# A change to a kernel

A Trainium2 kernel in Tile. Each change is traced through the code before it is run; then its result is given, and at the end why.

## The inputs

From the reference program:

~~~python
D_MODEL = 1024
BATCH = 1
SEQ = 512
DEPTH = 2
GRID_W = 64
CTX_LEN = 256
HEAD_DIM = 64
ATTN_DIM = D_MODEL // 2
N_Q_HEADS = ATTN_DIM // HEAD_DIM
N_KV_HEADS = N_Q_HEADS // 4
Q_PER_KV = N_Q_HEADS // N_KV_HEADS
KV_DIM = N_KV_HEADS * HEAD_DIM
GMLP_DIM = D_MODEL - ATTN_DIM
GMLP_GROUP_DIM = 128
N_GMLP_GROUPS = GMLP_DIM // GMLP_GROUP_DIM
CHUNK = 128
MIX_DIM = ATTN_DIM + GMLP_DIM
IN_DIM = ATTN_DIM + 2 * KV_DIM + 2 * GMLP_DIM
FF_DIM = 4 * D_MODEL
Q_BLOCK = 128
ROPE_THETA = 10000.0
EPS = 1e-6
N_MOD = 6
kernel_name = "hybrid_gmlp_gqa_prefix_dit"
_drawn_inputs = setup_inputs
def setup_inputs(seed: int = 0) -> dict:
    key = jax.random.key(seed)
    ks = jax.random.split(key, 17)
    f32 = jnp.float32
    nrm = lambda k, shape, s: (jax.random.normal(k, shape, f32) * s)
    gain = lambda k, shape: 1.0 + 0.02 * jax.random.normal(k, shape, f32)
    return {
        "x": nrm(ks[0], (BATCH, SEQ, D_MODEL), 1.0),
        "c": nrm(ks[1], (BATCH, D_MODEL), 1.0),
        "ctx": nrm(ks[2], (BATCH, CTX_LEN, D_MODEL), 1.0),
        "c_ctx": nrm(ks[3], (D_MODEL,), 1.0),
        "w_mod": nrm(ks[4], (DEPTH, D_MODEL, N_MOD * D_MODEL), D_MODEL ** -0.5),
        "b_mod": nrm(ks[5], (DEPTH, N_MOD * D_MODEL), 0.02),
        "norm1_g": gain(ks[6], (DEPTH, D_MODEL)),
        "w_in": nrm(ks[7], (DEPTH, D_MODEL, IN_DIM), D_MODEL ** -0.5),
        "q_norm_g": gain(ks[8], (DEPTH, HEAD_DIM)),
        "k_norm_g": gain(ks[9], (DEPTH, HEAD_DIM)),
        "gmlp_norm_g": gain(ks[10], (DEPTH, GMLP_DIM)),
        "w_spatial": nrm(ks[11], (DEPTH, N_GMLP_GROUPS, CHUNK, CHUNK), CHUNK ** -0.5),
        "b_spatial": gain(ks[12], (DEPTH, N_GMLP_GROUPS, CHUNK)),
        "w_out": nrm(ks[13], (DEPTH, MIX_DIM, D_MODEL), MIX_DIM ** -0.5),
        "norm2_g": gain(ks[14], (DEPTH, D_MODEL)),
        "w_ff1": nrm(ks[15], (DEPTH, D_MODEL, FF_DIM), D_MODEL ** -0.5),
        "w_ff2": nrm(ks[16], (DEPTH, FF_DIM, D_MODEL), FF_DIM ** -0.5),
    }
def setup_inputs(seed=0):
    import zlib
    import numpy as np
    out = dict(_drawn_inputs(seed))
    spreads = {}
    factors = {'ctx': 3.367,
     'norm1_g': 4.145,
     'q_norm_g': 8.0,
     'k_norm_g': 8.0,
     'gmlp_norm_g': 7.095,
     'b_spatial': 7.271,
     'norm2_g': 2.863}
    for name, (base, spread) in spreads.items():
        noise = np.random.default_rng([zlib.crc32(name.encode()), seed]).standard_normal(out[name].shape)
        drawn = base * np.exp(spread * noise) if base else spread * noise
        out[name] = __import__('jax').numpy.asarray(drawn.astype(out[name].dtype))
    for name, factor in factors.items():
        out[name] = (out[name] * factor).astype(out[name].dtype)
    return out
~~~

## The kernel

This version passes the check below. Parts that the changes do not touch are left out, as marked.

~~~python
from contextlib import ExitStack, nullcontext
import numpy as np
import concourse.bass as bass
import concourse.tile as tile
from concourse import mybir
from concourse._compat import with_exitstack
F32 = mybir.dt.float32
F32R = mybir.dt.float32r
I32 = mybir.dt.int32
AF = mybir.ActivationFunctionType
ALU = mybir.AluOpType
AX = mybir.AxisListType
D = 1024
KT = 8
SEQ = 512
CTX = 256
T = SEQ + CTX
DEPTH = 2
HD = 64
EPS = 1e-6
GELU_A = 0.044715
GELU_S = GELU_A * float(np.sqrt(2.0 / np.pi))
PK1 = {"c": (0, 8), "cc": (8, 16), "bmod": (16, 112), "ng": (112, 144), "gn": (144, 152), "ident": (152, 280), "sel": (280, 312)}
PK2 = {"qg": (0, 64), "kg": (64, 128), "bs": (128, 640)}
LATE = (3, None)
PAR = {"KF": 1, "XO": 1, "MS": 3, "KB": 6, "S0": 200.0, "S2": 1.0, "BK": 1, "CS": 0, "S1": 2400.0, "NS": 2, "CX": 0,
       "FM0": 'DA', "FM1": '', "FC": 7, "MP": [0, 1], "YC": [0, 1], "YK": [0], "RM": {}, "WP": ['out1', 'out0'],
# ... lines 28 to 34 stand in the diff
    return lambda: left.pop()() if left else None
class Flow:
    def __init__(self):
        self.vt = 0.0
        self.todo = []
        self.n = 0
        self.fillers = []
        self.busy = False
    def defer(self, delay, fn):
        self.n += 1
        self.todo.append((self.vt + delay, self.n, fn))
        self.todo.sort(key=lambda e: e[:2])
    def tick(self, ns=0.0):
        self.vt += ns
        if self.busy:
            return
        self.busy = True
        while self.todo and self.todo[0][0] <= self.vt:
            self.todo.pop(0)[2]()
        self.busy = False
    def fill(self, until):
        while self.vt < until:
# ... lines 57 to 66 left out
            self.tick()
    def fill0(self, until):
        while self.vt < until:
            self.vt = max(self.vt, min([until] + [e[0] for e in self.todo]))
            self.tick()
    def step(self):
        while self.fillers:
            try:
                if next(self.fillers[0]) != "wait":
                    break
                return
            except StopIteration:
                self.fillers.pop(0)
        self.tick()
    def drain(self):
        while self.todo:
            self.fill(self.todo[0][0] + 1e-6)
    def run_fillers(self):
        while self.fillers:
# ... lines 86 to 97 stand in the diff
        else:
            o += tok(l, 0)
# ... lines 100 to 108 stand in the diff
            o += mod(4) + mod(5)
            rest = mod(6) + mod(7) + mod(8) + mod(9) + mod(10) + mod(11)
            n = 0
            for c in FILL0:
                if c == "m":
                    o.append(rest.pop(0))
                elif c == "o":
                    if n % 4 == 0:
                        o.append(("out", 0, 0, n // 4))
# ... lines 118 to 123 left out
        for ch in range(8):
            if ch < 7:
                o.append(("ff1", l, ch * 4 + 4))
# ... lines 127 to 131 left out
def trunk(ctx: ExitStack, tc: tile.TileContext, xT, pk1, pk2, rope, wsT, w_mod, w_tok, w_u, w_out, w_ff1, w_ff2, outT):
    nc = tc.nc
    vec, act, pe, pool_e = nc.vector, nc.scalar, nc.tensor, nc.gpsimd
    fl = Flow()
    const = ctx.enter_context(tc.tile_pool(name="const", bufs=1))
    units = ctx.enter_context(tc.tile_pool(name="units", bufs=1))
    ring = ctx.enter_context(tc.tile_pool(name="ring", bufs=1))
    tmp = ctx.enter_context(tc.tile_pool(name="tmp", bufs=1))
    psum = ctx.enter_context(tc.tile_pool(name="psum", bufs=1, space=bass.MemoryType.PSUM))
    seq = [0]
    def nm(s):
        seq[0] += 1
        return f"{s}_{seq[0]}"
    def unit(tag, shape, dt=F32R):
        return units.tile(shape, dt, tag=tag, name=nm(tag))
    def tw(shape, dt=F32):
        return tmp.tile(shape, dt, tag="w", name=nm("w"), bufs=3)
    def tsm(shape, dt=F32):
        return tmp.tile(shape, dt, tag="s", name=nm("s"), bufs=3)
    def tk(shape, dt=F32R):
        return tmp.tile(shape, dt, tag="k", name=nm("k"), bufs=1)
    def small(n, dt=F32, tag="m", bufs=9):
        return tmp.tile([128, n], dt, tag=tag, name=nm(tag), bufs=bufs)
    def pa():
        return psum.tile([128, 1024], F32, tag="a", name=nm("pa"), bufs=2)
    def pb(shape=(128, 512)):
        return psum.tile(list(shape), F32, tag="b", name=nm("pb"), bufs=2)
    def pt(shape=(128, 512)):
        return psum.tile(list(shape), F32, tag="t", name=nm("pt"), bufs=2)
    def mm(out, a, b, start, stop, n):
        pe.matmul(out, a, b, start=start, stop=stop)
        fl.vt += max(n / 2.4, 113.0) + 3.0
    def split(hi, lo, src, eng=None):
        act.copy(hi, src)
        (eng or vec).tensor_tensor(out=lo, in0=src, in1=hi.bitcast(F32), op=ALU.subtract)
    order = block_order()
# ... lines 168 to 174 stand in the diff
            split(*held.pop(0))
    def pump():
        while state["live"] < RING and state["pos"] < len(order):
            key = order[state["pos"]]
            if key == ("ctx",):
                for i in range(4):
                    nc.sync.dma_start(X[i][:, :, SEQ:T], xT[i][:, :, SEQ:T])
                state["pos"] += 1
                continue
            src = dram[key[0]]
            for i in key[1:]:
                src = src[i]
            early = EARLY[state["pos"]] if state["pos"] < len(EARLY) else None
            if early:
                raw = unit(early, [128, 1024], F32)
            elif key[0] == "mod":
                two = [ring.tile([128, 1024], F32, tag=t, name=nm(t), bufs=RING) for t in ("hi", "lo")]
                for i in range(2):
                    nc.sync.dma_start(two[i], w_mod[0, key[2], key[3] + i])
                ready.append((key, *two))
                state["pos"] += 1
                state["live"] += 1
                continue
            else:
                raw = ring.tile([128, 1024], F32, tag="raw", name=nm("raw"), bufs=2)
            nc.sync.dma_start(raw, src)
            if key[0] == "mod":
                ready.append((key, raw, None))
                state["pos"] += 1
                continue
            hi = ring.tile([128, 1024], F32R, tag="hi", name=nm("hi"), bufs=RING)
            lo = ring.tile([128, 1024], F32R, tag="lo", name=nm("lo"), bufs=RING)
# ... lines 207 to 217 left out
    def take(*key):
        if not ready:
            settle()
        k, hi, lo = ready.pop(0)
        assert k == key, (k, key)
        return hi, lo
    def release(n=1):
        state["freed"] += n
        fl.defer(PAR["REL"], settle)
# ... lines 227 to 235 left out
        vec.tensor_tensor(out=t, in0=y, in1=y, op=ALU.mult)
        vec.scalar_tensor_tensor(out=t, in0=t, scalar=-0.703952253, in1=v, op0=ALU.mult, op1=ALU.mult)
        vec.scalar_tensor_tensor(out=y, in0=t, scalar=1.681914091, in1=y, op0=ALU.add, op1=ALU.mult)
        vec.tensor_tensor(out=t, in0=y, in1=y, op=ALU.mult)
        vec.tensor_tensor(out=r, in0=t, in1=v, op=ALU.mult)
        vec.tensor_scalar(t, r, 0.375, -1.25, op0=ALU.mult, op1=ALU.add)
        vec.tensor_tensor(out=t, in0=t, in1=r, op=ALU.mult)
        vec.scalar_tensor_tensor(out=y, in0=t, scalar=1.875, in1=y, op0=ALU.add, op1=ALU.mult)
# ... lines 244 to 246 left out
    P1 = lambda k: c1[:, PK1[k][0]:PK1[k][1]]
    ident = P1("ident")
    ones = const.tile([128, 128], F32, name="ones")
# ... lines 250 to 252 left out
    X = [unit(f"X{i}", [128, 2, T], F32) for i in range(4)]
# ... lines 254 to 259 left out
    vec.scalar_tensor_tensor(out=sc, in0=sc, scalar=1.0, in1=cin, op0=ALU.add, op1=ALU.mult)
# ... lines 261 to 265 left out
    def mod_chunk(l, j, lag=1200.0):
        ps = pb()
        ns = PAR["NS"] if j < 4 else 4
        rows = ns * 32
        for kb in range(0, 4, ns // 2):
# ... lines 271 to 292 left out
    def mod_wide(l):
        raw = tk([128, 2, 512], F32)
# ... lines 295 to 299 left out
        for j in range(12):
            conds = range(2 if j < 4 else 1)
            acc = unit("C1", [128, 2, 512], F32)
# ... lines 303 to 334 left out
    def mod_store(l, j, src, nc_=2):
        b0 = PK1["bmod"][0] + l * 48 + j * 4
        vec.tensor_tensor(out=modT[l][:, j * 4:j * 4 + 4, 0:nc_], in0=src, in1=c1[:, b0:b0 + 4].unsqueeze(2).broadcast_to([128, 4, nc_]), op=ALU.add)
        if j // 2 in (1, 4):
            w, k0 = (0 if j // 2 == 1 else 1), (j % 2) * 4
            g0 = PK1["ng"][0] + (l * 2 + w) * 8 + k0
            vec.scalar_tensor_tensor(out=Amod[l][w][:, k0:k0 + 4, 0:nc_], in0=modT[l][:, j * 4:j * 4 + 4, 0:nc_], scalar=1.0,
                                     in1=c1[:, g0:g0 + 4].unsqueeze(2).broadcast_to([128, 4, nc_]), op0=ALU.add, op1=ALU.mult)
    cx = kv0 = None
    ET = mybir.EngineType
    EN = {"D": ET.DVE, "P": ET.PE, "A": ET.Activation, "G": ET.Pool}
# ... lines 346 to 348 left out
    def run(gen):
        for _ in gen:
            fl.tick()
    class Norm:
        def __init__(self, l, w, off, n, cond):
            self.l, self.w, self.off, self.n, self.cond = l, w, off, n, cond
            self.acc = None
            self.tagn = 1 << (2 * l + w)
        def step(self, k):
            off, n = self.off, self.n
            if k == 0:
                tg = "acc0" if off == 0 else "acc1"
                self.acc = tmp.tile([128, n], F32, tag=tg, name=nm(tg), bufs=1)
                act.activation(self.acc, xk(0)[:, off:off + n], AF.Square)
                return
            sq = (tw if self is cx and PAR['SQ'] else tsm)([128, n])
# ... lines 365 to 377 stand in the diff
            r = rsqrt(v, o, self.l)
            o = 0
            for a in every:
                a.diag(r[:, o:o + a.n // 128])
                o += a.n // 128
        def diag(self, r):
            nt = self.n // 128
# ... lines 385 to 390 left out
        def apply(self, h, ks=range(KT), between=None):
            l, w, off, n, cond = self.l, self.w, self.off, self.n, self.cond
            B = lambda k: modT[l][:, w * 24 + k, cond:cond + 1]
            def low(k, t):
                (pool_e if k % 2 < PAR['LP'].get('%d%d%d' % (l, w, off // 256), 0) else vec).scalar_tensor_tensor(out=h[k][:, 1, off:off + n], in0=t, scalar=B(k), in1=h[k][:, 0, off:off + n].bitcast(F32), op0=ALU.add, op1=ALU.subtract)
            last = None
            for k in ks:
                t = tsm([128, n])
                vec.scalar_tensor_tensor(out=t, in0=xk(k)[:, off:off + n], scalar=Amod[l][w][:, k, cond:cond + 1], in1=self.bc[:, 0:n], op0=ALU.mult, op1=ALU.mult)
                act.activation(h[k][:, 0, off:off + n], t, AF.Identity, bias=B(k))
# ... lines 401 to 406 left out
        def finish_later(self, h, d1=None):
            def one():
                self.sums()
                fl.defer(d1 or PAR["N1%d%d" % (self.l, self.w)], two)
            def two():
                self.bcast()
                self.apply(h)
            fl.defer(PAR["N0%d%d" % (self.l, self.w)], one)
# ... lines 415 to 421 stand in the diff
            if k // 4 not in self.wb:
                self.wb[k // 4] = take(*self.key, k // 4)
            hi, lo = self.wb[k // 4]
            c = slice((k % 4) * 256, (k % 4 + 1) * 256)
            hk = self.h[k]
            return lambda ts: ((hk[:, 0, ts], hi[:, c]), (hk[:, 0, ts], lo[:, c]), (hk[:, 1, ts], hi[:, c]))
        def bank(self, tp):
            ps = (pt if self.early else pb)((128, 2, 256))
            self.left -= 1
            for t in range(2):
                ts = slice((tp * 2 + t) * 128, (tp * 2 + t + 1) * 128)
                for k in range(KT):
                    for i, (a, b) in enumerate(self.passes(k)(ts)):
                        mm(ps[:, t, :], a, b, k == 0 and i == 0, k == KT - 1 and i == 2, 256)
                    if k % 4 == 3:
                        if self.left == 0 and t == 1:
                            release()
                        fl.tick()
            self.sink(tp, ps)
            fl.tick()
        def wide(self, ks=range(KT)):
            if 0 in ks:
                self.left -= 2
                self.ps = [pa().rearrange("p (t n) -> p t n", t=2) for _ in range(2)]
            for k in ks:
                for t in range(4):
                    ts = slice(t * 128, t * 128 + 128)
                    for i, (a, b) in enumerate(self.passes(k)(ts)):
                        mm(self.ps[t // 2][:, t % 2, 0:256], a, b, k == 0 and i == 0, k == KT - 1 and i == 2, 256)
                fl.tick()
# ... lines 452 to 457 stand in the diff
        for whi, wlo, rhi, rlo in pairs:
            for a, b in ((whi, rhi), (whi, rlo), (wlo, rhi)):
                mm(dst, a, b[:, off:off + n], i == 0, i == tot - 1, n)
                i += 1
    def w8(wb, R):
        whi, wlo = wb
        return [(whi[:, k * 128:k * 128 + 128], wlo[:, k * 128:k * 128 + 128], R[k][:, 0, :], R[k][:, 1, :]) for k in range(KT)]
    def w4(wb, m, R):
        whi, wlo = wb
        o = (m % 2) * 128
        return [(whi[:, k * 256 + o:k * 256 + o + 128], wlo[:, k * 256 + o:k * 256 + o + 128], R[k][:, 0, :], R[k][:, 1, :]) for k in range(4)]
    def consts(l):
        k2 = const.tile([128, 640], F32, tag="k2", name=nm("k2"))
        nc.scalar.dma_start(k2, pk2[l])
        P2 = lambda k: k2[:, PK2[k][0]:PK2[k][1]]
        cs = tw([128, 2, 4, 32])
        nc.scalar.dma_start(cs, rope)
        G = const.tile([128, 2, 2, 4, 64], F32, tag="G", name=nm("G"))
# ... lines 476 to 482 left out
        wr = ring.tile([128, 512], F32, tag="raw", name=nm("raw"), bufs=2)
# ... lines 484 to 491 left out
    def layer(l, h, nxt, K, kv=None, kv0=0):
        last = l == DEPTH - 1
        TQ = SEQ if last else T
        NP = TQ // 256
        dense = DENSE[l]
        nd, dn = len(dense), dense[0][1]
        P2, G, ws, gnh = K
# ... lines 499 to 501 left out
        Q = []
        def qk(ps4, tp, nh, which):
            sq = tsm([128, 2, nh, 64])
            act.activation(sq, ps4, AF.Square)
            ss = small(2 * nh)
            vec.tensor_reduce(out=ss.rearrange("p (a b) -> p a b", b=nh), in_=sq, axis=AX.X, op=ALU.add)
            t1 = tw([128, 2, nh, 64])
            if tp < 2:
                bcast = lambda a: a.unsqueeze(2).broadcast_to([128, 2, nh, a.shape[-1]])
                vec.tensor_tensor(out=t1, in0=ps4, in1=bcast(G[:, which, 0, tp * 2:tp * 2 + 2, :]), op=ALU.mult)
                t2 = tsm([128, 2, nh, 64])
                for hf in range(2):
                    o, i = slice(hf * 32, hf * 32 + 32), slice(32 - hf * 32, 64 - hf * 32)
                    vec.tensor_tensor(out=t2[:, :, :, o], in0=ps4[:, :, :, i], in1=bcast(G[:, which, 1, tp * 2:tp * 2 + 2, o]), op=ALU.mult)
                (pool_e if l in PAR['R1'] else vec).tensor_tensor(out=t1, in0=t1, in1=t2, op=ALU.add)
            else:
                g = P2(("qg", "kg")[which]).unsqueeze(1).unsqueeze(1).broadcast_to([128, 2, nh, 64])
                vec.tensor_tensor(out=t1, in0=ps4, in1=g, op=ALU.mult)
            vec.tensor_scalar(ss, ss, 1.0 / HD, EPS, op0=ALU.mult, op1=ALU.add)
            r = rsqrt(ss, 2 * nh, l)
            (pool_e if l in PAR['R2'] else vec).tensor_tensor(out=t1, in0=t1, in1=r.rearrange("p (a b) -> p a b", b=nh).unsqueeze(3).broadcast_to([128, 2, nh, 64]), op=ALU.mult)
            return t1
        def stack(t1, nh, which):
            stk = tk([128, 2, nh, 192 if which else 128])
            act.copy(stk[:, :, :, 0:64], t1)
            (pool_e if l in PAR['SK'] else vec).tensor_tensor(out=stk[:, :, :, 64:128], in0=t1, in1=stk[:, :, :, 0:64].bitcast(F32), op=ALU.subtract)
            if which:
                act.copy(stk[:, :, :, 128:192], t1)
            return stk
        def turn(stk, tp, plan):
            for dst, hs in plan:
                p = pt()
                for i, (hh, c0) in enumerate(hs):
                    for t in range(2):
                        o = i * 256 + t * 128
                        pe.transpose(p[:, o:o + 128], stk[:, t, hh, c0:c0 + 128].bitcast(F32), ident)
# ... lines 538 to 544 stand in the diff
                stk = stack(t1, nh, which)
                late.append(once(lambda: turn(stk, tp, plan)))
                fl.defer(PAR["TURN%d" % l], late[0])
# ... lines 548 to 554 stand in the diff
            vps = ps[:, :, 128:256].rearrange("p t (h d) -> p t h d", d=64)
            vd = V[:, tp * 2:tp * 2 + 2]
# ... lines 557 to 576 stand in the diff
        with region('kv%d' % l):
            kv.wide(range(kv0, KT))
        U = [unit(f"C{i}", [128, 2, T], F32) for i in range(2)]
        def gelu2(dst, src, shape):
            t = tsm(shape)
            act.activation(t, src, AF.Square)
            vec.scalar_tensor_tensor(out=t, in0=t, scalar=1.0 / GELU_A, in1=src, op0=ALU.add, op1=ALU.mult)
            act.activation(t, t, AF.Tanh, scale=GELU_S)
            if dst is None:
                dst = t
            vec.scalar_tensor_tensor(out=dst, in0=t, scalar=1.0, in1=src, op0=ALU.add, op1=ALU.mult)
            return dst
        upart = {}
        def u_part(m, part):
            off, n = ((0, SEQ), (SEQ, CTX))[part]
            if part == 0:
                upart[m] = take("u", l, m)
            ps = (pt if PAR["BK"] == 2 and m and not part else pb)()[:, 0:n]
            fm_mms(ps, w8(upart[m], h), off, n)
            if part:
                release()
            fl.tick()
            gelu2(U[m // 2][:, m % 2, off:off + n], ps, [128, n])
        def u_tile(m):
            wb = take("u", l, m)
            ps = pb() if nd == 1 and m < 2 else pa()
            for i, (off, n) in enumerate(dense):
                fm_mms(ps[:, i * 512:i * 512 + n], w8(wb, h), off, n)
                if i == nd - 1:
                    release()
                fl.tick()
                u, src = U[m // 2][:, m % 2, off:off + n], ps[:, i * 512:i * 512 + n]
                if m == LATE[l]:
                    v = gelu2(None, src, [128, n])
                    pool_e.tensor_tensor(out=u, in0=v, in1=u, op=ALU.mult)
# ... lines 612 to 620 stand in the diff
                    vec.bn_stats(out=st[:, i, :], in_=v[:, i * 128:i * 128 + 128])
                    vec.bn_aggr(out=mv[:, i, :], in_=st[:, i, :])
                ve = small(4)
                vec.tensor_scalar(ve, mv[:, :, 1], 4 * EPS, None, op0=ALU.add)
# ... lines 625 to 633 stand in the diff
                    mx = pt((128, 2, 256))
                    for g in range(2):
                        for t in range(2):
                            c = slice(t * 256 + g * 128, t * 256 + g * 128 + 128)
                            w = slice((gp * 2 + g) * 128, (gp * 2 + g) * 128 + 128)
                            for i, (a, b) in enumerate(((0, 0), (0, 1), (1, 0))):
                                mm(mx[:, g, t * 128:t * 128 + 128], vg[:, a, c], ws[:, b, w], i == 0, i == 2, 128)
                    u = U[gp][:, :, tp * 256:tp * 256 + 256]
                    e = tsm([128, 2, 256])
                    for g in range(2):
                        G_ = gp * 2 + g
                        to = u if G_ == LATE[l] else e
                        vec.scalar_tensor_tensor(out=to[:, g, :].rearrange("p (t q) -> p t q", t=2), in0=mx[:, g, :].rearrange("p (t q) -> p t q", t=2),
                                                 scalar=gnh[:, G_:G_ + 1], in1=P2("bs")[:, G_ * 128:G_ * 128 + 128].unsqueeze(1).broadcast_to([128, 2, 128]),
                                                 op0=ALU.mult, op1=ALU.add)
                    gs = [g for g in range(2) if gp * 2 + g != LATE[l]]
                    gs = slice(gs[0], gs[-1] + 1)
# ... lines 651 to 666 stand in the diff
                elif s[0] in "wx":
                    u_part(int(s[1]), "wx".index(s[0]))
# ... lines 669 to 688 stand in the diff
                if s < e:
                    xs = xk(m)[:, s:e]
                    vec.scalar_tensor_tensor(out=xs, in0=src[:, s - off:e - off], scalar=modT[l][:, i * 8 + m, cond:cond + 1], in1=xs, op0=ALU.mult, op1=ALU.add)
        def proj4(keys, R, i, passes, bank, post=None, gates=None):
            wbs = {}
            for pi, parts in enumerate(passes):
                while gates and not gates[pi]():
                    yield "wait"
                for m in range(8):
                    if m // 2 not in wbs:
                        wbs[m // 2] = take(*keys, m // 2)
                    for q, (off, n) in enumerate(parts):
                        if bank == "b":
                            dst = pb()[:, 0:n]
                        else:
                            if q == 0:
                                banks = [pb(), pt()] if m % 3 == 2 else (lambda p: [p[:, 0:512], p[:, 512:1024]])(pa())
                            dst = banks[q][:, 0:n]
                        fm_mms(dst, w4(wbs[m // 2], m, R), off, n)
                        gate(i, m, off, n, dst)
                        if pi == len(passes) - 1 and q == len(parts) - 1 and m % 2:
                            release()
# ... lines 711 to 714 left out
        def attn_tile(j, blk, hh, qt, st):
# ... lines 716 to 720 left out
            ps = pa()
# ... lines 722 to 735 left out
            def second():
# ... lines 737 to 740 left out
                step = min(3, nkt)
                for k0 in range(0, nkt, step):
# ... lines 743 to 745 left out
                    src = tp_[:, 0:step * 128].rearrange("p (a b) -> p a b", b=128)
# ... lines 747 to 751 left out
            def third():
                if hh == 0:
                    st["mix"] = tmp.tile([128, 256], F32, tag="mix", name=nm("mix"), bufs=1)
# ... lines 755 to 758 left out
                for kt in range(nkt):
                    for s in (pth, ptl):
                        mm(o[:, 0:256], V[:, koff // 128 + kt, kvh, :], s[:, kt, :], n == 0, n == 2 * nkt - 1, 256)
                        n += 1
                if hh == 1:
                    for q in range(2):
                        pe.transpose(o[:, 256 + q * 128:384 + q * 128], st["rc", q], ident)
                    fl.vt += 220.0
                t = tmp.tile([64, 256], F32, tag="pv", name=nm("pv"), bufs=1)
                act.copy(t, o[64:128, 0:256])
                vec.tensor_tensor(out=mix[hh * 64:hh * 64 + 64, :], in0=o[0:64, 0:256], in1=t, op=ALU.add)
                if hh == 1:
                    vec.tensor_tensor(out=mix, in0=o[:, 256:512], in1=mix, op=ALU.mult)
                    b = slice(blk * 256, blk * 256 + 256)
                    split(Q[j][:, 0, b], Q[j][:, 1, b], mix, pool_e if l in PAR['QP'] else vec)
                    done[ctxq] += 1
            fl.defer(PAR["T%d" % l] if not ctxq else PAR["TC"], second)
# ... lines 776 to 783 stand in the diff
                        for qt in range(2):
                            attn_tile(j, blk, hh, qt, st)
                            fl.tick()
                            if last:
                                goal += period
                                fl.fill(goal)
                            else:
                                goal = max(goal, fl.vt) + period
                                fl.step()
                                fl.fill0(goal)
        def gm_out():
            make_gm()
            yield from proj4(("out", l, 0), GM, 2, [dense], "b")
# ... lines 797 to 815 left out
        h2, held = [], []
# ... lines 817 to 828 left out
        fl.fillers = [gm_out(), proj4(("out", l, 1), Q, 2, [[p[0:2]] for p in order2], "b", outpost, gates)]
# ... lines 830 to 842 left out
        def relu2(m, src, off, n):
# ... lines 844 to 846 left out
            hi = hd[:, 0, off:off + n]
            lo = hd[:, 1, off:off + n]
            if len(src.shape) == 3:
                hi, lo = (a.rearrange("p (a b) -> p a b", a=src.shape[1]) for a in (hi, lo))
# ... lines 851 to 853 left out
        def ff1_first():
# ... lines 855 to 857 left out
            for pi, (off, n, _) in enumerate(order2):
                ps = [pa() for _ in range(2)]
# ... lines 860 to 873 left out
                fl.drain()
        def ff1(m):
            wb = take("ff1", l, m)
            ps = pa()
# ... lines 878 to 885 left out
            src = ps.rearrange("p (a b) -> p a b", a=2)[:, 0:nd, 0:dn] if nd > 1 else ps[:, 0:dn]
            relu2(m, src, 0, TQ)
        fl.drain()
# ... lines 889 to 926 left out
        ET = mybir.EngineType
        eng = {"": (), "D": {ET.DVE}, "PD": {ET.PE, ET.DVE}, "P": {ET.PE}, "DQ": {ET.DVE, ET.Pool}, "DA": {ET.DVE, ET.Activation}, "DAG": {ET.DVE, ET.Activation, ET.Pool}, "A": {ET.Activation}, "AG": {ET.Activation, ET.Pool}, "DG": {ET.DVE, ET.Pool}, "G": {ET.Pool}, "PDA":{ET.PE, ET.DVE, ET.Activation}}[PAR["FM%d" % l]]
        if eng:
            with tc.manual_schedule(engines=eng):
# ... lines 931 to 935 left out
    def start():
        nonlocal held
        for k in range(KT):
            lat.step(k)
        run(mod_chunk(0, 0, PAR["S0"]))
        lat.sums()
        run(mod_chunk(0, 2, PAR["S2"]))
        convert()
        lat.bcast()
        fl.tick(PAR["S2"])
# ... lines 946 to 953 stand in the diff
            if k == 3:
                convert()
            kv0.wide([k])
            fl.tick()
        fl.tick(1.0)
        lat.apply(h0, range(4, KT), lambda k: convert() if k == 6 else None)
        for k in range(KT if PAR['CL'] == 1 else 0):
            cx.step(k)
        if PAR["CS"] == 0:
            cx.sums()
        kv0.wide(range(4, PAR["KB"]))
        if PAR["CS"] == 1:
            cx.sums()
# ... lines 967 to 969 left out
    lat, cx = Norm(0, 0, 0, 512, 0), Norm(0, 0, 512, 256, 1)
    h0 = [unit(f"A{k}", [128, 2, T]) for k in range(8)]
    kv0 = TokProj(0, 0, h0, 3, None)
    ET = mybir.EngineType
# ... lines 974 to 981 left out
    held = None
# ... lines 983 to 988 left out
def _layout(x, c, ctx, c_ctx, w_mod, b_mod, norm1_g, w_in, q_norm_g, k_norm_g, gmlp_norm_g, w_spatial, b_spatial,
            w_out, norm2_g, w_ff1, w_ff2):
    A = lambda a: np.asarray(a)
    C = np.ascontiguousarray
    f = np.float32
    L = DEPTH
    o = {}
    xt = np.concatenate([A(x)[0].T, A(ctx)[0].T], axis=1)
    o["xT"] = C(xt.reshape(4, 2, 128, T).transpose(0, 2, 1, 3))
    col = lambda v: A(v).reshape(-1, 128).T
    ng = np.stack([A(norm1_g), A(norm2_g)], 1)
    o["pk1"] = C(np.concatenate([col(A(c)[0]), col(c_ctx), col(b_mod), col(ng), col(gmlp_norm_g), np.eye(128, dtype=f), np.tile(np.eye(32, dtype=f), (4, 1))], axis=1))
    perm = np.arange(64).reshape(2, 2, 16).transpose(1, 0, 2).reshape(64)
    rows = lambda a: np.broadcast_to(a[:, None, :], (L, 128, a.shape[-1]))
    o["pk2"] = C(np.concatenate([rows(A(q_norm_g)[:, perm]), rows(A(k_norm_g)[:, perm]), rows(A(b_spatial).reshape(L, 512))], axis=2))
    r = np.repeat(np.arange(SEQ // 64, dtype=f), 64)
    cl = np.tile(np.arange(64, dtype=f), SEQ // 64)
    inv = (10000.0 ** (-np.arange(16, dtype=f) / 16)).astype(f)
    ang = np.stack([r[:, None] * inv, cl[:, None] * inv], axis=1).astype(f).reshape(4, 128, 32)
    o["rope"] = C(np.stack([np.cos(ang), np.sin(ang)]).astype(f).transpose(2, 0, 1, 3))
    o["wsT"] = C(A(w_spatial).transpose(0, 3, 1, 2).reshape(L, 128, 512))
    o["w_mod"] = C(A(w_mod).reshape(L, 4, 2, 128, 12, 512).transpose(0, 4, 1, 3, 2, 5).reshape(L, 12, 4, 128, 1024))
    w = A(w_in)
# ... lines 1012 to 1018 stand in the diff
    o["w_ff1"] = C(A(w_ff1).reshape(L, 8, 128, 32, 128).transpose(0, 3, 2, 1, 4).reshape(L, 32, 128, 1024))
    o["w_ff2"] = C(A(w_ff2).reshape(L, 8, 4, 128, 4, 256).transpose(0, 1, 4, 3, 2, 5).reshape(L, 8, 4, 128, 1024))
    return o
def kernel(**inputs):
    import concourse.bacc as _bacc
    from concourse.bass_utils import run_bass_kernel_spmd as _run
    nc = _bacc.Bacc("TRN2", target_bir_lowering=False, num_devices=1, dynamic_dma_scratch_size=1024)
    lay = _layout(**inputs)
    arrays, args = {}, []
    for name in _ORDER:
        a = lay[name]
        arrays[f"in_{name}"] = a
        args.append(nc.dram_tensor(f"in_{name}", a.shape, mybir.dt.from_np(a.dtype), kind="ExternalInput").ap())
# ... lines 1032 to 1035 left out
    o = np.asarray(r.results[0]["out_T"]).reshape(D, SEQ)
    return np.ascontiguousarray(o.T)[None]
~~~

## The check

Each version is built for the chip and then run in the instruction-level simulator with its race detector on. The run must end, and the outputs must be finite and agree with the reference within bounds. A version can fail by a data race, a semaphore race, a deadlock, NaN or inf, wrong values, a read of memory that it has not written, or a refusal by the build. The simulator fills memory that was never written with NaN and refuses most reads of bytes that still belong to an earlier tile. Tile gives a tile its slot at its first write; tiles of one tag take their slots in the order in which the code first writes them, while other ready work may be reordered; a deadlock over slots is found when the kernel is built.

## Change 1, to the kernel above

~~~diff
--- before.py
+++ after.py
@@ -28,7 +28,7 @@
        "QP": [1], "R1": [1], "R2": [1], "SK": [0], "VG": [], "VL": [0], "LP": {}, "SQ": 0, "CL": 0, "MQ": 0,
        "FG0": [[0, 1], [2, 3]], "FG1": [[0, 1], [2], [3]], "QK0": 10000.0, "QK1": 9300.0, "TURN0": 3600.0,
        "TURN1": 5800.0, "G0": 13600.0, "G1": 22100.0, "T0": 6600.0, "T1": 7000.0, "TC": 1000.0, "PV0": 3100.0,
-       "PV1": 9800.0, "NC": 21600.0, "REL": 4100.0, "MV": 260.0, "NP": 14, "P0": 1600.0, "P1": 3400.0, "PC": 1300.0,
+       "PV1": 9800.0, "NC": 12000.0, "REL": 4100.0, "MV": 260.0, "NP": 14, "P0": 1600.0, "P1": 3400.0, "PC": 1300.0,
        "N001": 3500.0, "N010": 1800.0, "N011": 2000.0, "N101": 2600.0, "N110": 2000.0, "N111": 3900.0}
 def once(fn):
     left = [fn]
@@ -86,12 +86,12 @@
             self.fill(self.vt + 1.0)
 FILL0 = "mmoooooooomomom.mom.mom.mom.mo.oo"
 EARLY = [f"A{i}" for i in range(7, 3, -1)] + [f"B{i}" for i in range(7)] + ["C0", "C1"] + [f"A{i}" for i in range(7, 3, -1)]
-PLAN = (("w0", "w1", "x0", "kv", "A0", "u2", "A1", "A2", "x1", "B0", "B1", "B2"),
-        ("u0", "u3", "A0", "A1", "kv", "u1", "u2", "B0", "B1"))
+PLAN = (("w0", "w1", "x0", "kv", "x1", "G0", "u2", "G1", "G2"),
+        ("u0", "u3", "u1", "kv", "G0", "u2", "G1"))
 def block_order():
     o = []
     mod = lambda j: [("mod", 0, j, kb) for kb in range(0, 4, 1 if j < 4 else 2)]
-    tok = lambda l, g: [("tok", l, g, kb) for kb in range(2)]
+    tok = lambda l, g: [("tok", l, b) for b in ((0, 1), (2, 3, 4, 5), (6, 7, 8, 9))[g]]
     for l in range(DEPTH):
         if l == 0:
             o += mod(0) + mod(2) + tok(0, 0)[:1] + mod(1) + mod(3) + [("ctx",)] * (not PAR["XO"]) + tok(0, 0)[1:] + [("ctx",)] * PAR["XO"]
@@ -100,9 +100,9 @@
         for s in PLAN[l]:
             if s[0] in "uw":
                 o.append(("u", l, int(s[1])))
-            elif s in ("A0", "B0"):
-                o += tok(l, 3 if s == "A0" else 4)
-        o += tok(l, 1) + tok(l, 2)
+            elif s == "G0":
+                o += tok(l, 2)
+        o += tok(l, 1)
         if LATE[l] is not None:
             o.append(("u", l, LATE[l]))
         if l == 0:
@@ -168,7 +168,7 @@
     dram = {"mod": w_mod, "tok": w_tok, "u": w_u, "out": w_out, "ff1": w_ff1, "ff2": w_ff2}
     state = {"pos": 0, "live": 0, "freed": 0}
     ready = []
-    RING = 4
+    RING = 5
     held = []
     def convert():
         if held:
@@ -365,13 +365,24 @@
             act.activation(sq, xk(k)[:, off:off + n], AF.Square)
             eng = pool_e if k < 7 and PAR["NP"] & self.tagn or self is cx else vec
             eng.tensor_tensor(out=self.acc, in0=self.acc, in1=sq, op=ALU.add)
+        def pairs(self):
+            off, n = self.off, self.n
+            for i in range(4):
+                sq = tsm([128, 2, n]) if i else tmp.tile([128, 2, n], F32, tag="acc1", name=nm("acc1"), bufs=1)
+                act.activation(sq, X[i][:, :, off:off + n], AF.Square)
+                if i:
+                    pool_e.tensor_tensor(out=self.two, in0=self.two, in1=sq, op=ALU.add)
+                else:
+                    self.two = sq
         def sums(self, *others):
             every = (self,) + others
             ps = pt()
             o = 0
             for a in every:
                 for t in range(a.n // 128):
-                    pe.matmul(ps[:, o:o + 1], a.acc[:, t * 128:(t + 1) * 128], ones[:, 0:1], start=True, stop=True)
+                    parts = [a.acc] if a.acc is not None else [a.two[:, 0], a.two[:, 1]]
+                    for i, p in enumerate(parts):
+                        pe.matmul(ps[:, o:o + 1], p[:, t * 128:(t + 1) * 128], ones[:, 0:1], start=i == 0, stop=i == len(parts) - 1)
                     o += 1
             v = small(o)
             vec.tensor_scalar(v, ps[:, 0:o], 1.0 / D, EPS, op0=ALU.mult, op1=ALU.add)
@@ -415,7 +426,7 @@
     class TokProj:
         def __init__(self, l, grp, h, npair, sink):
             self.h, self.npair, self.sink, self.left = h, npair, sink, npair
-            self.key = ("tok", l, grp)
+            self.key = ("tok", l)
             self.wb = {}
             self.early = PAR["BK"] == 1 and kv0 is None
         def passes(self, k):
@@ -452,6 +463,28 @@
             if KT - 1 in ks:
                 for tp in range(2):
                     self.sink(tp, self.ps[tp][:, :, 0:256])
+    class TokWide:
+        def __init__(self, l, b0, h, npair, sink):
+            self.l, self.b0, self.h, self.npair, self.sink = l, b0, h, npair, sink
+            self.wb = []
+        def bank(self, tp):
+            ps = pa().rearrange("p (t n) -> p t n", t=2)
+            for kb in range(4):
+                if tp == 0:
+                    self.wb.append(take("tok", self.l, self.b0 + kb))
+                hi, lo = self.wb[kb]
+                for t in range(2):
+                    ts = slice((tp * 2 + t) * 128, (tp * 2 + t + 1) * 128)
+                    for k2 in range(2):
+                        k = kb * 2 + k2
+                        hk, c = self.h[k], slice(k2 * 512, k2 * 512 + 512)
+                        for i, (a, b) in enumerate(((hk[:, 0, ts], hi[:, c]), (hk[:, 0, ts], lo[:, c]), (hk[:, 1, ts], hi[:, c]))):
+                            mm(ps[:, t, :], a, b, k == 0 and i == 0, k == KT - 1 and i == 2, 512)
+                    if t and tp == self.npair - 1:
+                        release()
+                    fl.tick()
+            self.sink(tp, ps)
+            fl.tick()
     DENSE = {0: ((0, 384), (384, 384)), 1: ((0, 512),)}
     def fm_mms(dst, pairs, off, n):
         tot, i = 3 * len(pairs), 0
@@ -538,7 +571,7 @@
                 act.copy(dst[:, :, tp * 256:tp * 256 + 256], p.rearrange("p (h t) -> p h t", h=2))
             fl.vt += 110.0 * 4 * len(plan)
         turns = []
-        def turned(t1, nh, which, tp, plan):
+        def turned(t1, nh, which, tp, plan, need=0):
             late = []
             @once
             def one():
@@ -548,7 +581,7 @@
             def all_of_it():
                 one()
                 late[0]()
-            turns.append(all_of_it)
+            turns.append((need, all_of_it))
             fl.defer(PAR["QK%d" % l], one)
         def sink_kv(tp, ps):
             t1 = qk(ps[:, :, 0:128].rearrange("p t (h d) -> p t h d", d=64), tp, 2, 1)
@@ -557,20 +590,14 @@
             act.copy(vd[:, :, :, 0:64], vps)
             vec.tensor_tensor(out=vd[:, :, :, 64:128], in0=vps, in1=vd[:, :, :, 0:64].bitcast(F32), op=ALU.subtract)
             turned(t1, 2, 1, tp, [(kA, [(0, 0), (1, 0)]), (kB, [(0, 64), (1, 64)])])
-        def sink_q(grp):
-            def f(tp, ps):
-                if tp == 0:
-                    for f_ in mixes if grp else ():
-                        f_()
-                    if not grp:
-                        for f_ in mixes[0:NP]:
-                            f_()
-                        for g in range(2):
-                            split_gm(g, f"G{g}", pool_e)
-                    Q.extend(unit(f"B{3 + grp * 2 + i}", [128, 2, T]) for i in range(2))
-                t1 = qk(ps.rearrange("p t (h d) -> p t h d", d=64), tp, 4, 0)
-                turned(t1, 4, 0, tp, [(Q[grp * 2 + i], [(2 * i, 0), (2 * i + 1, 0)]) for i in range(2)])
-            return f
+        def sink_q(tp, ps):
+            if tp == 0:
+                for f_ in mixes:
+                    f_()
+                Q.extend(unit(f"B{3 + i}", [128, 2, T]) for i in range(4))
+            for grp in range(2):
+                t1 = qk(ps[:, :, grp * 256:grp * 256 + 256].rearrange("p t (h d) -> p t h d", d=64), tp, 4, 0)
+                turned(t1, 4, 0, tp, [(Q[grp * 2 + i], [(2 * i, 0), (2 * i + 1, 0)]) for i in range(2)], grp)
         if kv is None:
             kv = TokProj(l, 0, h, 3, None)
         kv.sink = sink_kv
@@ -612,9 +639,9 @@
                 else:
                     gelu2(u, src, [128, n])
         mixes = []
-        def sink_g(gp):
-            def f(tp, ps):
-                v = gelu2(None, ps.rearrange("p t n -> p (t n)"), [128, 512])
+        def sink_g(gp, tp, v):
+            if True:
+                v = v.rearrange("p t n -> p (t n)")
                 st = small(24, tag="bn", bufs=2).rearrange("p (a b) -> p a b", b=6)
                 mv = small(8, tag="mv", bufs=2).rearrange("p (a b) -> p a b", b=2)
                 for i in range(4):
@@ -625,9 +652,9 @@
                 r = rsqrt(ve, 4, l)
                 for i in range(4):
                     (pool_e if l in PAR['VG'] else vec).tensor_scalar(v[:, i * 128:i * 128 + 128], v[:, i * 128:i * 128 + 128], mv[:, i, 0:1], r[:, i:i + 1], op0=ALU.subtract, op1=ALU.mult)
-                if len(mixes) > 1:
-                    mixes[-2]()
-                vg = unit(("B5", "B6")[len(mixes) % 2], [128, 2, 512])
+                if len(mixes) > 3:
+                    mixes[-4]()
+                vg = unit(f"B{3 + len(mixes) % 4}", [128, 2, 512])
                 split(vg[:, 0, :], vg[:, 1, :], v, pool_e if l in PAR['VL'] else vec)
                 @once
                 def mixing():
@@ -651,16 +678,12 @@
                     pool_e.tensor_tensor(out=u[:, gs], in0=e[:, gs], in1=u[:, gs], op=ALU.mult)
                 mixes.append(mixing)
                 fl.defer(PAR["G%d" % l], mixing)
-            return f
-        GM = []
-        def split_gm(g, home, eng):
-            gm = unit(home, [128, 2, T])
-            src = U[g // 2][:, g % 2, 0:TQ]
-            act.copy(gm[:, 0, 0:TQ], src)
-            eng.tensor_tensor(out=gm[:, 1, 0:TQ], in0=src, in1=gm[:, 0, 0:TQ].bitcast(F32), op=ALU.subtract)
-            GM.append(gm)
+        def sink_gates(tp, ps):
+            vs = [gelu2(None, ps[:, :, gp * 256:gp * 256 + 256], [128, 2, 256]) for gp in range(2)]
+            for gp in range(2):
+                sink_g(gp, tp, vs[gp])
         with region('proj%d' % l):
-            gproj = {}
+            gproj = TokWide(l, 6, h, NP, sink_gates)
             for s in PLAN[l]:
                 if s[0] == "u":
                     u_tile(int(s[1]))
@@ -669,20 +692,21 @@
                 elif s == "kv":
                     kv.bank(2)
                 else:
-                    gp = "AB".index(s[0])
-                    if s[1] == "0":
-                        gproj[gp] = TokProj(l, 3 + gp, h, NP, sink_g(gp))
-                    gproj[gp].bank(int(s[1]))
+                    gproj.bank(int(s[1]))
         with region('q%d' % l):
-            for g in range(2):
-                qp = TokProj(l, 1 + g, h, NP, sink_q(g))
-                for tp in range(NP):
-                    qp.bank(tp)
+            qp = TokWide(l, 2, h, NP, sink_q)
+            for tp in range(NP):
+                qp.bank(tp)
             if LATE[l] is not None:
                 u_tile(LATE[l])
+        GM = []
         def make_gm():
-            for g in range(2, 4):
-                split_gm(g, f"A{g}", pool_e if g > 2 or l == 0 else vec)
+            for g in range(4):
+                gm = unit(f"A{g}", [128, 2, T])
+                src = U[g // 2][:, g % 2, 0:TQ]
+                act.copy(gm[:, 0, 0:TQ], src)
+                (pool_e if g > 1 else vec).tensor_tensor(out=gm[:, 1, 0:TQ], in0=src, in1=gm[:, 0, 0:TQ].bitcast(F32), op=ALU.subtract)
+                GM.append(gm)
         def gate(i, m, off, n, src):
             for a, b, cond in ((0, SEQ, 0), (SEQ, T, 1)):
                 s, e = max(a, off), min(b, off + n)
@@ -776,8 +800,9 @@
         def attention(blks, period):
             goal = fl.vt
             for j in range(4):
-                for f in turns[0:3 + NP * (1 + j // 2)]:
-                    f()
+                for need, f in turns:
+                    if need <= j // 2:
+                        f()
                 for blk in blks:
                     st = {}
                     for hh in range(2):
@@ -946,8 +971,7 @@
         lat.apply(h0, range(4))
         kv0.passes(0)
         run(mod_chunk(0, 1, PAR["S1"]))
-        for k in range(KT if PAR['CL'] == 0 else 0):
-            cx.step(k)
+        cx.pairs()
         g = mod_chunk(0, 3, 1.0)
         for k in range(4):
             next(g)
@@ -1012,7 +1036,8 @@
     wq = w[:, :, 0:512].reshape(L, D, 8, 64)[..., perm].reshape(L, D, 512)
     wk = w[:, :, 512:640].reshape(L, D, 2, 64)[..., perm].reshape(L, D, 128)
     wt = np.concatenate([wk, w[:, :, 640:768], wq, w[:, :, 1280:1792]], axis=2)
-    o["w_tok"] = C(wt.reshape(L, 2, 4, 128, 5, 256).transpose(0, 4, 1, 3, 2, 5).reshape(L, 5, 2, 128, 1024))
+    rows2 = lambda a, n: a.reshape(L, D // 128 // n, n, 128, a.shape[-1]).transpose(0, 1, 3, 2, 4).reshape(L, D // 128 // n, 128, 1024)
+    o["w_tok"] = C(np.concatenate([rows2(wt[:, :, 0:256], 4), rows2(wt[:, :, 256:768], 2), rows2(wt[:, :, 768:1280], 2)], axis=1))
     o["w_u"] = C(w[:, :, 768:1280].reshape(L, 8, 128, 4, 128).transpose(0, 3, 2, 1, 4).reshape(L, 4, 128, 1024))
     wo = A(w_out).reshape(L, 2, 4, 128, 4, 256).transpose(0, 1, 4, 3, 2, 5).reshape(L, 2, 4, 128, 1024)
     o["w_out"] = C(wo[:, ::-1])
~~~

### Trace

1. Hunks in order.
 - `PAR["NC"]` goes 21600 → 12000: a defer delay.
 - `PLAN`, `block_order`: token blocks become `("tok", l, b)`, b in 0..9. Gates are one group `G0..`; q is one group.
 - `RING` 4 → 5: tags `hi` and `lo`, 4096 B each.
 - `Norm.pairs`: context squares in tag `acc1`, now [128,2,256]. `sums` takes one or two parts.
 - `TokProj.key` is shortened. `TokWide` is new: PSUM tag `a`, 512 columns per bank.
 - `turned` gains `need`; `turns` holds `(need, fn)`.
 - `sink_q` is one sink with two t1 tiles per pair; Q sits in B3..B6.
 - `sink_g` / `sink_gates`: vg rotates over B3..B6 and mixes are forced four back.
 - `split_gm` goes; `make_gm` writes A0..A3.
 - `attention` runs only the turns with `need <= j // 2`.
 - `start` calls `cx.pairs()`. `_layout` rebuilds `w_tok`.

2. Layout. `rows2(a, 4)` on 256 columns gives (L,2,128,1024). `rows2(a, 2)` on 512 columns gives (L,4,128,1024), twice. Concatenated, there are 10 blocks: 0-1 kv, 2-5 q, 6-9 gates. Within a q or gate block, columns `k2*512 : k2*512+512` are K-tile kb*2+k2, as `TokWide` slices them. It agrees.

3. Does `take` see the keys in order? Layer 0 takes u0 and u1, then G0 takes tok 6..9, then u2, then q 2..5, then u3. `block_order` emits the same list. The four gate blocks are held until tp = 2 while u2 needs one more, so five slots: RING = 5 fits. Layer 1: u0, u3, u1, tok 6..9, u2, tok 2..5, matching. Whether the extra early block gets its deferred split depends on lines left out (207-217, 967-981) and is not guessed.

4. PSUM. `ps[:, t, :]` is 512 fp32, one 2 KiB bank. `start` falls on k = 0, i = 0 of each t, and each t has its own bank, so no start clears another open group (the Trainium skill's PSUM page gives the clear the whole bank). Closed.

5. Space. Unit tags G0 and G1 (6144 B each, 12288) disappear, RING adds 8192, and acc1 adds at most 1024. The printed net is negative.

6. `cx.pairs`: the first square writes the acc1 tile, and three tsm tiles are added on Pool from SBUF, which is legal there. `cx.acc` stays None, so `sums` uses `two[:, 0]` and `two[:, 1]` with start then stop. Sum over 8 k: correct.

7. Gates. `vs` holds two of three `s` slots, and a forced mix takes the third. In layer 0 a gp = 1 mix reads U[1] of u2. It is deferred 13600, while u2 costs about 48·163 = 7.8 µs and comes straight after G0, so the write precedes in code. At len(mixes) = 4, `mixes[-4]` is mixes[0], the B3 user, forced before B3 is reused. Closed.

8. `make_gm` on A0..A3: printed readers of h in these tags (gates, q, late u) precede it. Tags used inside attn_tile are left out.

9. q sink timing. One bank is 48 matmuls at 512/2.4 + 3 = 216.3 ns, 10.38 µs, with ticks every 2.6 µs. Each sink defers two `one`s by QK (10000 or 9300), both firing at the last kb tick of the following bank, before its sink. So at most two old t1 tiles precede the next pair in tag `w` (3 slots), their readers emitted already. No fault there.

10. What about tag `k`, bufs = 1? Both `one`s pop in the same `tick` loop, so the code emits stk_a, stk_b, and only TURN later turn_a, turn_b. stk_b's first write waits for turn_a's transposes, which need stk_a and a `t` slot only. That alone is no cycle.

11. Layer 0 into attention. At sink tp2 (time S) the tp1 pair's stacks have just been emitted; their turns are due at S + 3.6 µs. `u_tile(3)` follows, and its first tick is at 24·163 = 3.9 µs, so turn_a1 and turn_b1 are emitted there. Attention then runs a2's stack and turn with tag `k` settled; b2's stack comes later. Closed for layer 0.

12. Layer 1: NP = 2, `LATE[1]` None, so nothing printed stands after the q banks. Let sink tp0 be at v. The `one`s are due at v + 9.3 and fire at v + 10.38: stk_a0, stk_b0 emitted, turns due at v + 10.38 + 5.8 = v + 16.18. Sink tp1 follows at v + 10.38, then one tick, then the region ends. `turns` is now kv, a0 (need 0), b0 (need 1), a1 (need 0), b1 (need 1).

13. At j = 0 `if need <= j // 2` admits a0 and a1 and skips b0. If attention begins before v + 16.18, a0 emits turn_a0; a1's `one` emits stk_a1 and its `late[0]` emits turn_a1. turn adds to `fl.vt` but does not tick, so turn_b0 is emitted only afterwards. Code order in tag `k`: a0, b0, a1. Code order in tag `t`: turn_a0's p, turn_a1's p, then turn_b0's p.

14. Can that proceed? stk_a1's first write needs the single `k` slot, held by stk_b0 until turn_b0's transposes read it. turn_b0 writes p tiles of tag `t`, which get slots after turn_a1's p tiles, since one tag's tiles are first written in code order. turn_a1's p is first written by transposes of stk_a1. So stk_a1 → turn_b0 → turn_a1 → stk_a1: a cycle. Reordering ready PE work does not break it, because the two tag orders make it.

15. Does anything avoid it? The old slice `turns[0:3 + NP * (1 + j // 2)]` ran a prefix of the list, so no stack was passed over; the new filter passes b0 over. Only a virtual-time advance of 5.8 µs with a tick between the q region and attention would emit turn_b0 first. Printed lines there (definitions, `fl.fillers = [...]`) advance nothing; lines 797-815, 817-828 and 830-842 are left out.

16. Weighing. Layout, key order, PSUM groups, gate slots and layer 0 close. The open finding is layer 1's skipped b0 turn: tags `k` and `t` order stk_b0, stk_a1 and their transposes into a cycle on any schedule, unless an unseen line ticks 5.8 µs forward. The forecast is a deadlock over slots, found when the kernel is built.

Verdict before the run: it deadlocks (chance of passing: 27 in 100).

### Result

The version deadlocked.

~~~text
DeadlockException: Deadlock detected!
Tile k_1691_9835 (needed by I-9836, InstTensorCopy from kernel.py::559) is waiting for a slot of tag 'k' of pool 'tmp' (bufs=1); all of that tag's slots are held by k_1678_9792.
Tile pa_1724_9960 (needed by I-9961, InstMatmult from kernel.py::162) is waiting for a slot of tag 'a' of pool 'psum' (bufs=2); all of that tag's slots are held by pa_1705_9890, pa_1714_9930.
Tile w_1707_9897 (needed by I-9899, InstActivation from kernel.py::754) is waiting for a slot of tag 'w' of pool 'tmp' (bufs=3); all of that tag's slots are held by w_1681_9799, w_1686_9813, w_1696_9857.
Tile hi_1799_10253 (needed by I-10255, InstTensorCopy from kernel.py::165) is waiting for a slot of tag 'hi' of pool 'ring' (bufs=5); all of that tag's slots are held by hi_1669_9761, hi_1672_9767, hi_1675_9785, hi_1731_9989, hi_1763_10114.
Tile raw_2082_11448 (needed by I-11449, InstDMACopy from kernel.py::200) is waiting for a slot of tag 'raw' of pool 'ring' (bufs=2); all of that tag's slots are held by raw_1798_10251, raw_1830_10380.
If the tiles on a line above must be live at the same time, raise bufs= for their tag or give some of them another tag.
  line 1058, in kernel: with tile.TileContext(nc) as tc:
~~~

## Trying a fix

Steps 12 to 14 found it: k_1691_9835 is stk_a1, k_1678_9792 is stk_b0, and w_1681_9799 is a1's source. The filter `need <= j // 2` skips b0. A repair must run every turn listed before the last needed one.

~~~diff
--- before.py
+++ after.py
@@ -801,7 +801,7 @@
             goal = fl.vt
             for j in range(4):
-                for need, f in turns:
-                    if need <= j // 2:
-                        f()
+                end = max(i for i, (need, _) in enumerate(turns) if need <= j // 2) + 1
+                for _, f in turns[0:end]:
+                    f()
                 for blk in blks:
                     st = {}
~~~

In layer 1 the prefix at j = 0 is six turns, so turn_b0 is emitted before stk_a1 and tag k is free for it. In layer 0 it is eight. Only the last b turn stays deferred; its t1 keeps one of three w slots, where the old slice could leave two b tiles waiting. The risk is a second fault in attention or the later ring traffic, whose lines are partly left out. A pass is more likely than not. Chance of passing: 74 in 100.

The patched version passed the check.

The run confirms that the prefix clears the deadlock and that nothing else failed; the patched version was not run on a chip. It cures the fault, giving up b0's delayed turn before attention in layer 1, while the last b turn stays deferred. "A repair must run every turn listed before the last needed one" is too strong: of the skipped turns only b0 had begun, so emitting that one's second half would break this cycle.

## Why change 1 failed

Tile first writes the tiles of one tag in code order, so the last reader of a single-slot tile must not need a slot of another tag in which a tile that waits for that tile's successor comes first. Before the change, `turns[0:3 + NP * (1 + j // 2)]` ran a prefix of a list ordered by group, and no turn was passed over.

On a chip. The build stops while the instructions are being ordered, so no program exists and nothing reaches a chip.

The trace in hindsight. Steps 12 to 14 decided it, and the result bears them out. The message confirms the holder and the waiter in tag `k`; the tag `t` half stays inferred from the code.

Step 9 is false in "ticks every 2.6 µs". `fl.tick()` stands inside `for t in range(2)`, so a tick follows every 6 matmuls, 1.30 µs. The seventh tick is at 9.08 µs and the eighth at 10.38 µs, so in each layer's second q bank the delay still ends at the eighth. In layer 0's third q bank the two turns of the first pair add 1.76 µs to `fl.vt`, so the seventh tick is at 10.84 µs and the `one`s fire there. That is still before the sink, so the count of `w` tiles holds. It also makes step 11's "S + 3.6 µs" about S + 2.3 µs, and the turns are still emitted at the first tick of `u_tile(3)`.

Steps 3, 8 and 15 rested in part on left-out lines. The failing build settles step 15's doubt: nothing there emitted turn_b0 first. The patched version keeps `RING = 5` and leaves `pump` as it was, and it passed, so step 3's open question about the extra early block hid no fault that the check finds. The same holds for the tags that step 8 left open.

To carry over. When a change lets a loop skip entries of a list of deferred two-part jobs, check whether a skipped job's tile already holds the last free slot of a tag while its reader is still unemitted, and whether a later job's tiles then come before that reader in another tag.
